# A change to a kernel

A Trainium2 kernel in raw Bass. Each change is traced through the code before it is run; then its result is given, and at the end why.

## The inputs

From the reference program:

~~~python
D_MODEL = 2048
BATCH = 1
SEQ = 512
DEPTH = 1
CHUNK = 64
EPS = 1e-6
SSM_WIDTH = D_MODEL // 4
SSM_GROUP = 16
SSM_GROUPS = SSM_WIDTH // SSM_GROUP
SSM_STATE = 64
MLSTM_WIDTH = D_MODEL - SSM_WIDTH
MLSTM_HEADS = 4
MLSTM_HEAD_DIM = MLSTM_WIDTH // MLSTM_HEADS
CONV_WIDTH = 4
PEER_HEADS = 8
PEER_QUERY_DIM = 256
PEER_NKEYS = 128
PEER_TOPK = 16
PEER_EXPERTS = PEER_NKEYS * PEER_NKEYS
PEER_TOKEN_BLOCK = 128
IN_SPLITS = (SSM_WIDTH, MLSTM_WIDTH, MLSTM_WIDTH, MLSTM_HEADS, MLSTM_HEADS, D_MODEL, D_MODEL)
IN_WIDTH = sum(IN_SPLITS)
IN_OFFSETS = tuple(int(o) for o in np.cumsum(IN_SPLITS)[:-1])
kernel_name = 'hybrid_s5_mlstm_peer_block'
~~~

The reference program's inputs, by name, type and shape:

~~~text
x: float32 [1, 512, 2048]
norm1_g: float32 [1, 2048]
w_in: float32 [1, 2048, 7688]
lam_re: float32 [1, 32, 64]
lam_im: float32 [1, 32, 64]
log_dt: float32 [1, 32]
b_re: float32 [1, 32, 64, 16]
b_im: float32 [1, 32, 64, 16]
c_re: float32 [1, 32, 16, 64]
c_im: float32 [1, 32, 16, 64]
d_skip: float32 [1, 512]
w_glu: float32 [1, 512, 4096]
conv_w: float32 [1, 4, 1536]
conv_b: float32 [1, 1536]
w_q: float32 [1, 4, 384, 384]
w_k: float32 [1, 4, 384, 384]
w_v: float32 [1, 4, 384, 384]
b_i: float32 [1, 4]
b_f: float32 [1, 4]
mh_gain: float32 [1, 1536]
mlstm_skip: float32 [1, 1536]
w_mlstm_out: float32 [1, 1536, 2048]
w_out: float32 [1, 2048, 2048]
norm2_g: float32 [1, 2048]
w_query: float32 [1, 2048, 2048]
key1: float32 [1, 8, 128, 128]
key2: float32 [1, 8, 128, 128]
expert_u: float32 [1, 16384, 2048]
expert_v: float32 [1, 16384, 2048]
norm_f_g: float32 [2048]
~~~

## The kernel

This version passes the check below. Parts that the changes do not touch are left out, as marked.

~~~python
from contextlib import ExitStack
import numpy as np
import concourse.bass as bass
from concourse import mybir
ALU = mybir.AluOpType
ACT = mybir.ActivationFunctionType
AX_X = mybir.AxisListType.X
F32 = mybir.dt.float32
F32R = mybir.dt.float32r
I32 = mybir.dt.int32
U32 = mybir.dt.uint32
P = 128
T = 512
D = 2048
KC = D // P
# ... lines 16 to 18 left out
STATE, GROUP, GROUPS = 64, 16, 32
PH, NKEY, TOPK = 8, 128, 16
EPS = 1e-6
UNIT = 2048
# ... lines 23 to 35 stand in the diff
EARLY = GROUPS_E
U_PAIR = U_DOWN + 4 * (EARLY - 1)
N_STREAM = U_PAIR + 8 * (GROUPS_E - EARLY) + 4
GROUPS_D = GROUPS_E // 2
# ... lines 40 to 45 stand in the diff
LOG2E, LN2_HI, LN2_LO = 1.4426950408889634, 0.693359375, -2.12194440e-4
ROUND = 12582912.0
# ... lines 48 to 50 left out
def build(nc, a, out_d):
    ctx = ExitStack()
    with ctx:
        base = (nc.sbuf_base + 63) // 64 * 64
        room = nc.sbuf_usable_end - base
        def S(name, shape, dt, kb):
            size = 4 * int(np.prod(shape[1:]))
            assert kb * 1024 + size <= room, (name, kb * 1024 + size, room)
            return nc.alloc_sbuf_tensor_at(name, shape, dt, offset=base + int(kb * 1024))
        def sem(name):
            return ctx.enter_context(nc.semaphore(name))
# ... lines 62 to 65 left out
        ones = S("ones", [P, P], F32, 202.75)
        ones_r = S("ones_r", [P, P], F32R, 203.25)
        ident = S("ident", [P, P], F32, 203.75)
# ... lines 69 to 74 stand in the diff
        xt = S("xt", [P, 2, T], F32, 184)
        sqf = S("sqf", [P, 2, T], F32, 192)
        sq_sum = S("sq_sum", [P, T], F32, 200)
# ... lines 78 to 146 left out
        h2 = S("h2", [P, KC, T], F32, 48)
        t_hi = S("t_hi", [P, KC, T], F32R, 96)
        t_lo = S("t_lo", [P, KC, T], F32R, 128)
# ... lines 150 to 168 left out
        slot = S("slot", [P, 3, TB, PH, TOPK], F32, 176)
        sgl = S("sgl", [P, 2, T], F32, 192)
# ... lines 171 to 190 stand in the diff
        hg = S("hg", [P, KC - FIN_V, T], F32, 148)
# ... lines 192 to 194 left out
        mm = [bank("mm0"), bank("mm1")]
        sb_ = [bank("sc0"), bank("sc1")]
        dn, st = bank("dn"), bank("st")
        pv = [bank("pv0"), bank("pv1")]
        heads_out = [pv[0], pv[1], st]
        qkv_bank = [mm[0], mm[1], sb_[0], sb_[1], mm[0], mm[1], mm[0], mm[1], mm[0], mm[1]]
        bank_parts = [b[:].rearrange("p (t a j) -> p t a j", t=2, a=2) for b in (pv[0], pv[1], sb_[0], sb_[1])]
# ... lines 202 to 207 stand in the diff
        xm_d = nc.dram_tensor("xm_d", (MC, 2, P, T), F32R).ap()
        xc_d = nc.dram_tensor("xc_d", (MC, 2, P, T), F32R).ap()
# ... lines 210 to 219 stand in the diff
        proj_done, proj_free = sem("proj_done"), sem("proj_free")
        vec_in, x_in = sem("vec_in"), [sem(f"x_in{i}") for i in range(4)]
        wif_in, craw_in = sem("wif_in"), sem("craw_in")
        const_done = sem("const_done")
        sq_done, qsum_done, ssq_done, rt_done = sem("sq_done"), sem("qsum_done"), sem("ssq_done"), sem("rt_done")
# ... lines 225 to 228 left out
        small_done, chunk_done = sem("small_done"), sem("chunk_done")
# ... lines 230 to 250 left out
        qp_done, qhi_done, qlo_done = sem("qp_done"), sem("qhi_done"), sem("qlo_done")
# ... lines 252 to 254 left out
        tr_done, trc_done = sem("tr_done"), sem("trc_done")
# ... lines 256 to 258 left out
        up_out, up_in = [sem("up_out0"), sem("up_out1")], [sem("up_in0"), sem("up_in1")]
# ... lines 260 to 271 stand in the diff
        dve_step, pool_step = sem("dve_step"), sem("pool_step")
# ... lines 273 to 277 left out
        def _(sp):
            for i in range(4):
                sp.dma_start(x[:, 4 * i:4 * i + 4, :], a["xT"][:, 4 * i:4 * i + 4, :]).then_inc(x_in[i], 16)
                if i == 0:
                    sp.dma_start(raw[:, 0, :], a["stream"][0]).then_inc(raw_in[0], 16)
            sp.dma_start(raw[:, 1, :], a["stream"][1]).then_inc(raw_in[1], 16)
            with sp.Fori(1, U_DOWN // 2) as m:
                for k in range(2):
                    sp.wait_ge(hi_done, 2 * m + k - 1)
                    sp.wait_ge(lo_done, 2 * m + k - 1)
                    sp.dma_start(raw[:, k, :], a["stream"][2 * m + k]).then_inc(raw_in[k], 16)
            gg_src = g_d.rearrange("n i (g j) t -> g i n (j t)", j=8)
            def load_down(g, v):
                sp.wait_ge(hi_done, U_DOWN + 8 * g + v - 1)
                sp.wait_ge(lo_done, U_DOWN + 8 * g + v - 1)
                sp.dma_start(raw[:, v % 2, :], a["stream"][U_DOWN + 8 * g + 4 * (v % 2) + v // 2])\
                    .then_inc(raw_in[v % 2], 16)
            for g in range(GROUPS_D - 1):
                for v in range(8):
# ... lines 297 to 301 left out
                    if v == 0:
                        sp.wait_ge(proj_done, O_UP + N_UP)
                        if g:
                            sp.wait_ge(gated_done, 8 * g)
# ... lines 306 to 312 stand in the diff
                sp.wait_ge(done, n)
                sp.dma_start(out_d[:, c0:c1, :], fin[:, c0:c1, :]).then_inc(fin_out, 16)
# ... lines 315 to 320 left out
            sp.wait_ge(fin_out, 16 * 6)
        @block.gpsimd
        def _(pool):
            n = [0]
            def step(ins):
                n[0] += 1
                ins.then_inc(pool_step, 1)
                pool.wait_ge(pool_step, n[0])
# ... lines 329 to 461 left out
            pool.wait_ge(hflo_done, MC)
# ... lines 463 to 481 stand in the diff
                pool.tensor_tensor(wlo[:, nk, :], raw[:, nk, :], whi[:, nk, :].bitcast(F32), ALU.subtract)\
                    .then_inc(lo_done, 1)
            pool.wait_ge(proj_free, O_UP)
            pool.dma_start(h2_d, h2[:]).then_inc(h2_copied, 16)
            pool.wait_ge(khi_done, 1)
            pool.wait_ge(lo_done, U_HEAD + 4)
            pool.tensor_tensor(key_lo, key_raw[:], key_hi.bitcast(F32), ALU.subtract).then_inc(klo_done, 1)
            def indices(hd):
                for r in range(2):
                    pool.wait_ge(eq_done, 2 * hd + r + 1)
                    for tb in range(TB):
                        e = eqs[r][:, tb * TOPK:(tb + 1) * TOPK, :]
                        last = pool.tensor_tensor(
                            e, e, i12[:, r, tb, :].unsqueeze(1).to_broadcast([P, TOPK, TOPK]), ALU.mult)
# ... lines 496 to 552 stand in the diff
                pool.tensor_tensor(fin[:, d, :], hg[:, d - FIN_V, :], rs[:], ALU.mult).then_inc(finp_done, 1)
        @block.scalar
        def _(act):
            def met():
                act.wait_ge(const_done, 4)
            def split_hi(m, k, free=None):
# ... lines 559 to 561 left out
                act.activation(whi[:, k, :], raw[:, k, :], ACT.Copy).then_inc(hi_done, 1)
            def next_hi(m, k, free):
                nm, nk = (m, 1) if k == 0 else (m + 1, 0)
                split_hi(nm, nk, free)
# ... lines 566 to 568 left out
            act.wait_ge(const_done, 4)
# ... lines 570 to 680 left out
            def head(h):
# ... lines 682 to 686 left out
                def weights(s):
                    act.wait_ge(en_done, 4 * h + s + 1)
                    act.activation(ex[:, s % 2, 0:T - P * s], ex[:, s % 2, 0:T - P * s], ACT.Exp).then_inc(ex_done, 1)
# ... lines 690 to 769 left out
            def norm_high(d):
# ... lines 771 to 774 left out
                else:
                    act.wait_ge(qp_done, 2)
                act.activation(t_hi[:, d, :], xt[:, d % 2, :], ACT.Copy).then_inc(ahi_done, 1)
            def first_query(k):
                act.wait_ge(qs_done, k + 1)
                act.activation(qq_hi[:, k, :], tq[:, k, :], ACT.Copy).then_inc(qhi_done, 1)
# ... lines 781 to 785 left out
            next_hi(U_HEAD // 2 + 1, 0, (qp_done, 2))
            for d in range(12, KC):
# ... lines 788 to 822 stand in the diff
                queries(hd)
                softmax_exp(hd - 1)
                ups(hd)
# ... lines 826 to 832 stand in the diff
                    for v in range(3):
# ... lines 834 to 839 stand in the diff
                    act.wait_ge(gst_out[s2], 16 * r2)
                    for s in range(4):
                        m, n = U_HOT // 2 + 2 * block_no + s // 2, 4 * block_no + s
                        next_hi(m, s % 2, (proj_done, O_UP + N_HOT + n))
                        for b in range(4):
                            act.wait_ge(hot_used, 8 + 4 * n + b + 1)
                            act.activation(gst[:, s2, :, 8 * s + 2 * b:8 * s + 2 * b + 2],
# ... lines 847 to 853 stand in the diff
                act.wait_ge(gated_done, n + 1)
                act.activation(actb[:, par, 0, v, :], gl[:, v % 2, :], ACT.Copy).then_inc(acthi_done, 1)
            with act.Fori(0, (U_DOWN - 8 - U_PLAIN) // 4) as r:
                for s in range(4):
# ... lines 858 to 870 stand in the diff
                else:
                    act.wait_ge(v_done, 16 * g + 2 * v)
                split_hi((U_DOWN + v + 1) // 2 + 4 * g, (v + 1) % 2)
            act.wait_ge(proj_done, O_UP + N_UP)
# ... lines 875 to 881 left out
            def squares(chunks):
                for d in chunks:
                    act.wait_ge(qsum_done, KC + 1 + d)
                    act.wait_ge(acct_free, d // 4 + 1)
                    act.wait_ge(v_free, 8 + 16 * (GROUPS_D - 1) + d + 1)
                    act.activation(sqf[:, d % 2, :], h2[:, d, :], ACT.Square).then_inc(sq_done, 1)
# ... lines 888 to 905 left out
        def _(dve):
            n = [0]
            def step(ins):
                n[0] += 1
                ins.then_inc(dve_step, 1)
                dve.wait_ge(dve_step, n[0])
# ... lines 912 to 927 left out
            def next_lo(m, k):
                nm, nk = (m, 1) if k == 0 else (m + 1, 0)
                split_lo(nm, nk)
# ... lines 931 to 1047 left out
            for i in range(1, 9):
                c0, s0 = ptab[:, 0, i - 1, :], ptab[:, 1, i - 1, :]
# ... lines 1050 to 1054 left out
            def conv(n, k):
# ... lines 1056 to 1060 left out
                for lag in (1, 2, 3):
                    ins = dve.scalar_tensor_tensor(o[:, lag:T], i[:, 0:T - lag], tap[3 - lag], o[:, lag:T],
# ... lines 1063 to 1161 left out
            with dve.Fori(0, SC) as c:
# ... lines 1163 to 1168 left out
                for k in range(4):
# ... lines 1170 to 1176 left out
                    for lv in range(5, 9):
# ... lines 1178 to 1183 left out
                        ins = dve.scalar_tensor_tensor(ts_[:, w:2 * w], tc_[:, 0:w], psin, dtmp[:, 1, 0:w],
# ... lines 1185 to 1252 left out
            def qkv(h, j):
                dve.wait_ge(qkv_hi_done, 10 * h + j + 1)
                src = qkv_bank[j]
                if j < 3:
                    ins = dve.tensor_tensor(q_lo[:, j, :], src[:], q_hi[:, j, :].bitcast(F32), ALU.subtract)
                elif j < 6:
                    ins = dve.scalar_tensor_tensor(k_lo[:, j - 3, :], src[:], HD ** -0.5,
                                                   k_hi[:, j - 3, :].bitcast(F32), ALU.mult, ALU.subtract)
                else:
                    ins = dve.tensor_tensor(v_lo[:, j - 6, :], src[:, 0:HD], v_hi[:, j - 6, :].bitcast(F32),
# ... lines 1263 to 1473 left out
            def gates(one, hd):
# ... lines 1475 to 1479 left out
                for r in range(2):
                    dve.wait_ge(eqm_done, 2 * hd + r + 1)
                    dve.tensor_reduce(slot[:, 1 + r, :, hd, :], eqs[r].rearrange("p (b k) a -> p b k a", b=TB),
                                      AX_X, ALU.add).then_inc(slot_done, 1)
# ... lines 1484 to 1493 left out
            gates(one, PH - 1)
            dve.wait_ge(trc_done, 3)
            dve.tensor_tensor(gate_lo[:, 0:TD], dn[:, 0:TD], gate_hi[:, 0:TD].bitcast(F32), ALU.subtract)\
# ... lines 1497 to 1513 stand in the diff
            iota_b = iota[:].unsqueeze(1).to_broadcast([P, 8, P])
            dve.wait_ge(h2_copied, 16)
            lo_cols = gate_lo[:].rearrange("p (n w) -> p n w", w=8)
            def hot_rows(n8, b):
                dve.wait_ge(hot_used, 4 * n8 + 4)
                dve.tensor_tensor(hot_j[:, b, :, :], iota_b, j_cols[:, n8, :].unsqueeze(2).to_broadcast([P, 8, P]),
                                  ALU.is_equal).then_inc(hotj_done, 1)
# ... lines 1521 to 1529 stand in the diff
                for b in range(4):
                    dve.wait_ge(gcopy_done, 4 * n8 + b + 1)
# ... lines 1532 to 1553 stand in the diff
                                  ALU.mult).then_inc(gated_done, 1)
            def act_low(par, v, n):
                dve.wait_ge(acthi_done, n + 1)
                dve.tensor_tensor(actb[:, par, 1, v, :], gl[:, v % 2, :], actb[:, par, 0, v, :].bitcast(F32),
                                  ALU.subtract).then_inc(actlo_done, 1)
            def down_lo(g, v):
                split_lo((U_DOWN + v + 1) // 2 + 4 * g, (v + 1) % 2)
            def add_down(g, q):
                for b in range(4):
                    dve.wait_ge(v_done, 16 * g + 4 * q + b + 1)
# ... lines 1564 to 1586 stand in the diff
                        dve.wait_ge(gn_in, 16 * g + 16)
                    dve.wait_ge(upn_in[v % 2], 64 * g + 16 * (v // 2) + 16)
# ... lines 1589 to 1591 left out
                        add_down(g, v // 2)
# ... lines 1593 to 1609 stand in the diff
            def add_gathered():
# ... lines 1611 to 1614 left out
            last = BATCH * (GROUPS_D - 2)
            for v in range(8):
# ... lines 1617 to 1624 stand in the diff
                    add_gathered()
                if v % 2 == 1:
                    add_down(GROUPS_D - 1, v // 2)
            dve.wait_ge(v_free, 8 + 16 * GROUPS_D)
            norm_scale(2, pv[0])
            dve.sem_inc(small_done, 1)
# ... lines 1631 to 1635 left out
        def _(pe):
            def mm3(out, lh, ll, rh, rl, start, stop):
                pe.matmul(out, lh, rh, start=start, stop=False)
                pe.matmul(out, lh, rl, start=False, stop=False)
                return pe.matmul(out, ll, rh, start=False, stop=stop)
            def w(k, c0, width=P):
                return whi[:, k, c0:c0 + width], wlo[:, k, c0:c0 + width]
            def proj(m, k, o, rh, rl, kc=KC, b=None, c0=0, wait=True):
                if wait:
                    pe.wait_ge(lo_done, 2 * m + k + 1)
                pe.wait_ge(proj_free, o - 1)
                out = mm[k if b is None else b][:]
                for d in range(kc):
                    last = mm3(out, *w(k, c0 + P * d), rh[:, d, :], rl[:, d, :], d == 0, d == kc - 1)
                last.then_inc(proj_done, 1)
# ... lines 1651 to 1845 left out
            pe.wait_ge(lo_done, U_WO + 1)
            pe.wait_ge(proj_free, O_WO - 1)
# ... lines 1848 to 1856 left out
            proj(U_HEAD // 2 - 1, 0, O_UP - 2, mg_hi, mg_lo)
            pe.wait_ge(lo_done, U_HEAD)
            pe.wait_ge(proj_free, O_UP - 2)
# ... lines 1860 to 1867 stand in the diff
                    if first and k == 0:
# ... lines 1869 to 1874 left out
                last.then_inc(qp_done, 1)
            def key_scores(hd):
                for k in range(2):
                    pe.wait_ge(qlo_done, 2 * hd + k + 1)
                    pe.wait_ge(sco_free, 4 * hd)
                    for tb in range(TB):
                        ts_, c = slice(P * tb, P * tb + P), 2 * NKEY * (tb % 2)
                        bank_ = key_bank[k][tb // 2]
                        pe.matmul(bank_[:, c:c + 2 * NKEY].rearrange("p (a j) -> p a j", a=2), qq_hi[:, k, ts_],
                                  key_both[:, :, hd, k, :], start=True, stop=False)
                        last = pe.matmul(bank_[:, c:c + NKEY], qq_lo[:, k, ts_], key_hi[:, hd, k, :],
# ... lines 1886 to 1912 stand in the diff
                    pe.wait_ge(qlo_done, 2 * PH)
                    for v in range(3):
                        for tb in range(TB - 1):
# ... lines 1916 to 1922 stand in the diff
                    m, k, n = U_HOT // 2 + 2 * r + s // 2, s % 2, 4 * r + s
# ... lines 1924 to 1930 stand in the diff
                                if v % 2 == 0:
                                    pe.wait_ge(gps_free, 4 * n + v // 2 + 1)
                                one = pe.matmul(vo[v // 2][:, 2 * P * (v % 2):2 * P * (v % 2) + 2 * P], hot_i[:, k, v, :],
                                                hot_jg[:, k, v, :, :].rearrange("p a j -> p (a j)"), start=True, stop=True)
                                if v % 2 == 1:
                                    one.then_inc(hot_used, 1)
# ... lines 1937 to 1943 stand in the diff
                if v < 2:
# ... lines 1945 to 1955 left out
            pe.wait_ge(gps_free, 4 + 16 * BLOCKS)
            pe.wait_ge(glo_done, 1)
            pe.sem_inc(v_free, 8)
            with pe.Fori(0, GROUPS_D - 1) as g:
                for v in range(8):
                    if v == 2:
                        pe.wait_ge(proj_free, O_UP + N_UP)
                    down(g, v)
            for v in range(8):
                if v == 2:
                    pe.wait_ge(acc_done, SLOTS)
                    for b in range(4):
                        pe.wait_ge(v_free, 8 + 16 * (GROUPS_D - 1) + b + 1)
# ... lines 1969 to 1973 left out
                    pe.wait_ge(acct_free, 4)
# ... lines 1975 to 1981 stand in the diff
            last.then_inc(ssq_done, 1)
# ... lines 1983 to 1985 left out
def _stream(i):
# ... lines 1987 to 1994 left out
    for h in range(HEADS):
# ... lines 1996 to 1998 left out
        b[:, 0:3 * HD], b[:, 3 * HD:5 * HD] = k.reshape(P, -1), v[:, 1:3].reshape(P, -1)
    s[U_YB:U_WO, :, 0:ML_W] = _blocks(i["w_mlstm_out"][0])
# ... lines 2001 to 2009 stand in the diff
# ... lines 2010 to 2031 left out
def _s5_tables(i):
    b_tab = np.zeros((SC + 1, P, 2, P), np.float32)
    c_tab = np.zeros((P, 2, 16, 32), np.float32)
    for g in range(GROUPS):
        c, k, half = g // 8, g // 2 % 4, g % 2
        ch, st = 32 * k + GROUP * half, STATE * half
# ... lines 2038 to 2041 left out
def kernel(**inputs):
# ... lines 2043 to 2051 left out
    keys = np.stack([i["key1"][0], i["key2"][0]], 1)
    arrays = {
# ... lines 2054 to 2059 stand in the diff
    out = nc.dram_tensor("out", (P, KC, T), F32, kind="ExternalOutput").ap()
# ... lines 2061 to 2064 left out
~~~

## The check

Each version is built for the chip and then run in the instruction-level simulator with its race detector on. The run must end, and the outputs must be finite and agree with the reference within bounds. A version can fail by a data race, a semaphore race, a deadlock, NaN or inf, wrong values, a read of memory that it has not written, or a refusal by the build. The simulator fills memory that was never written with NaN and refuses most reads of bytes that still belong to an earlier tile. The race detector takes semaphore waits and drains, with what follows from them, as order. Queue order serves between TensorE's matmuls and transposes, except in the row-tile case below; on another engine it does not order a compute instruction's write after an earlier compute instruction's read, whatever the distance. It also counts as data races, when nothing orders them, two engines on one PSUM bank and 32-partition quadrant, reads included; two matmuls from different row tiles of one tiling mode into one bank and quadrant; and two Pool instructions in which different Q7 cores both read or both write the same 16 partitions, the cores being counted from each operand's start partition. A wait on an engine's compute instruction covers its earlier compute instructions. Most reads of SBUF or PSUM bytes last written under another tensor's name are refused, padding included.

## Change 1, to the kernel above

~~~diff
--- before.py
+++ after.py
@@ -23,13 +23,14 @@
 U_SSM, U_XM, U_Z, U_GA, U_GB = 0, 4, 16, 28, 44
 U_GLU, U_QKV, U_YB, U_WO = 60, 68, 76, 92
 U_HEAD = 108
-U_FILL = U_HEAD + 6 * PH
+HEAD_UPS = 2
+U_FILL = U_HEAD + (2 + HEAD_UPS) * PH
 U_HOT = U_FILL + 4
 GROUPS_E = 32
 TD = T - P
 BLOCKS = TD // 32
 N_UP = 4 * GROUPS_E
-N_FILL, N_HOT = 4 * PH, 4 * PH + 4
+N_FILL, N_HOT = HEAD_UPS * PH, HEAD_UPS * PH + 4
 N_PLAIN = N_HOT + 4 * BLOCKS
 U_PLAIN = U_HOT + 4 * BLOCKS
 U_DOWN = U_FILL + N_UP - N_FILL
@@ -40,6 +41,8 @@
 SLOTS = PH * TOPK
 FIN_V = 11
 BATCH = 9
+HOT_DOTS = 4 * BLOCKS
+DOT_TILES = 50
 O_GLU, O_QKV, O_YB, O_WO, O_UP = 60, 92, 132, 148, 164
 V_G1, V_G2, V_GF, V_DSKIP, V_CW, V_CB, V_GAIN, V_SKIP = 0, 16, 32, 48, 52, 100, 112, 124
 V_LRE, V_LIM, V_LDT, V_BI, V_BF, N_VEC = 136, 152, 168, 184, 185, 186
@@ -69,6 +72,7 @@
         tri = S("tri", [P, P], F32, 204.25)
         iota = S("iota", [P, P], F32, 204.75)
         rs = S("rs", [P, T], F32, 205.25)
+        ident_r = S("ident_r", [P, P], F32R, 201)
         sq = S("sq", [P, 2, T], F32, 176)
         ms = S("ms", [P, T], F32, 180)
         nt = S("nt", [P, T], F32, 182)
@@ -171,20 +175,20 @@
         slot_t = S("slot_t", [P, 2, T], F32, 82)
         gate_hi = S("gate_hi", [P, T], F32R, 80)
         gate_lo = S("gate_lo", [P, T], F32, 86)
-        hot_i = S("hot_i", [P, 2, 8, P], F32R, 48)
-        hot_j = S("hot_j", [P, 2, 8, P], F32, 56)
+        hot_i = S("hot_i", [P, 2, 8, T], F32R, 96)[:, :, :, TD:T]
+        hot_j = S("hot_j", [P, 2, 8, T], F32R, 128)[:, :, :, TD:T]
         hot_jg = S("hot_jg", [P, 2, 8, 2, P], F32R, 64)
         gst = S("gst", [P, 2, P, 32], F32, 160)
         gl = S("gl", [P, 2, TD], F32, 196)
         gg = S("gg", [P, 2, 6144], F32, 80)[:, :, 0:BLOCKS * 256].rearrange("p r (n w) -> p r n w", w=256)
         actb = S("actb", [P, 2, 11264], F32R, 116)[:, :, 0:16 * TD].rearrange("p r (a j t) -> p r a j t", a=2, t=TD)
-        idx_f = S("idx_f", [P, 4, SLOTS], F32, 88)
-        tok = S("tok", [P, 1], F32, 90)
-        idx_v = S("idx_v", [P, 4, SLOTS], U32, 92)
-        idx_e = S("idx_e", [P, SLOTS], U32, 94)
-        gate3 = S("gate3", [P, SLOTS], F32, 94.5)
-        el = S("el", [P, SLOTS], F32, 95)
-        ac = S("ac", [P, SLOTS], F32, 95.5)
+        t_tok = S("t_tok", [P, D], F32, 88)
+        gu = [S(f"gu{i}", [P, D], F32, kb) for i, kb in enumerate((48, 56, 160, 168, 176, 184))]
+        idx = S("idx", [P, SLOTS], U32, 199)
+        gate3 = S("gate3", [P, SLOTS], F32, 199.5)
+        dots = S("dots", [P, SLOTS], F32, 200)
+        ac = S("ac", [P, SLOTS], F32, 200.5)
+        sq_fin = S("sq_fin", [P, T], F32, 92)
         acc = S("acc", [P, D], F32, 96)
         gv = [S(f"gv{i}", [P, D], F32, kb) for i, kb in enumerate((140, 148, 184))]
         sql = S("sql", [P, 4, T], F32, 140)
@@ -202,6 +206,7 @@
         vo = [pv[0], pv[1], sb_[0], sb_[1]]
         vo2 = [vo, [mm[0], mm[1], dn, st]]
         key_bank = [[sb_[0], sb_[1]], [dn, st]]
+        tt_bank = [sb_[0], sb_[1], st, sb_[0]]
         hsq = (hs[:, 0, :], hs[:, 1, :], hs2[:])
         eqs = (eq[:], cand[:].rearrange("p b k a -> p (b k) a"))
         spill = nc.dram_tensor("spill", (44, P, T), F32).ap()
@@ -210,10 +215,9 @@
         u_d = nc.dram_tensor("u_d", (SC, 2, P, T), F32R).ap()
         uf_d = nc.dram_tensor("uf_d", (SC, P, T), F32).ap()
         ya_d = nc.dram_tensor("ya_d", (KC, P, T), F32).ap()
-        ev_d = nc.dram_tensor("ev_d", (NKEY * NKEY, D), F32).ap()
         gates_d = nc.dram_tensor("gates_d", (3, HEADS, T), F32).ap()
         h2_d = nc.dram_tensor("h2_d", (P, KC, T), F32).ap()
-        up_d = nc.dram_tensor("up_d", (N_UP, P, T), F32).ap()
+        up_d = nc.dram_tensor("up_d", (N_UP, P, TD), F32).ap()
         g_d = nc.dram_tensor("g_d", (BLOCKS, P, P, 32), F32).ap()
         raw_in = [sem("raw_in0"), sem("raw_in1")]
         hi_done, lo_done = sem("hi_done"), sem("lo_done")
@@ -260,12 +264,13 @@
         h2_copied, g_in = sem("h2_copied"), sem("g_in")
         gated_done, acthi_done, actlo_done = sem("gated_done"), sem("acthi_done"), sem("actlo_done")
         v_done, v_free, half_done = sem("v_done"), sem("v_free"), sem("half_done")
-        el_in, ac_done, acc_done = sem("el_in"), sem("ac_done"), sem("acc_done")
-        gv_in = [sem(f"gv_in{i}") for i in range(3)]
+        row_in = [sem(f"row_in{i}") for i in range(4)]
+        dot_done, ac_done, acc_done = sem("dot_done"), sem("ac_done"), sem("acc_done")
+        plain_fills = (SLOTS - HOT_DOTS) // 4
+        row_fills = [plain_fills + HOT_DOTS // 2, plain_fills + HOT_DOTS // 2, plain_fills]
         acct_done, acct_free = sem("acct_done"), sem("acct_free")
         qc_done, qs_done = sem("qc_done"), sem("qs_done")
         gn_in, upn_in = sem("gn_in"), [sem("upn_in0"), sem("upn_in1")]
-        ev_out = sem("ev_out")
         fin_done, fin_out = sem("fin_done"), sem("fin_out")
         finp_done, hg_done = sem("finp_done"), sem("hg_done")
         sql_done = sem("sql_done")
@@ -306,7 +311,7 @@
                         sp.dma_start(gg[:, (g + 1) % 2, :, :], gg_src[g + 1]).then_inc(gn_in, 16)
                     sp.wait_ge(actlo_done, 8 * g + v + 7)
                     sp.wait_ge(up_out[v % 2], 64 * g + 16 * (v // 2) + 80)
-                    sp.dma_start(gl[:, v % 2, :], up_d[8 * g + 8 + v, :, 0:TD]).then_inc(upn_in[v % 2], 16)
+                    sp.dma_start(gl[:, v % 2, :], up_d[8 * g + 8 + v]).then_inc(upn_in[v % 2], 16)
             for v in range(8):
                 load_down(GROUPS_D - 1, v)
             def store(done, c0, c1, n):
@@ -463,19 +468,19 @@
             pool.dma_start(key_raw[:], a["keys"]).then_inc(key_in, 16)
             for b in range(2):
                 pool.dma_start(xres[:, b, :], a["xT"][:, b, :]).then_inc(xr_in[b], 16)
-            def add_square(r, d, buf, b):
+            def add_square(r, d, total, buf, b):
                 pool.wait_ge(qsum_done, (KC + 1) * r + d + 1)
                 pool.wait_ge(sq_done, KC * (r + 1) + d + 1)
-                pool.tensor_tensor(sq_sum[:], sq_sum[:], buf[:, b, :], ALU.add).then_inc(qsum_done, 1)
+                pool.tensor_tensor(total[:], total[:], buf[:, b, :], ALU.add).then_inc(qsum_done, 1)
             pool.wait_ge(pv_free, MC)
             pool.memset(sq_sum[:], 0.0).then_inc(qsum_done, 1)
             with pool.Fori(0, KC // 2 - 1) as p:
                 for b in range(2):
-                    add_square(0, 2 * p + b, sq, b)
+                    add_square(0, 2 * p + b, sq_sum, sq, b)
                     pool.wait_ge(proj_free, O_WO + 2 * p + b + 1)
                     pool.dma_start(xres[:, b, :], a["xT"][:, 2 * p + b + 2, :]).then_inc(xr_in[b], 16)
             for b in range(2):
-                add_square(0, KC - 2 + b, sq, b)
+                add_square(0, KC - 2 + b, sq_sum, sq, b)
             def next_lo(m, k):
                 nm, nk = (m, 1) if k == 0 else (m + 1, 0)
                 pool.wait_ge(hi_done, 2 * nm + nk + 1)
@@ -496,57 +501,60 @@
                     last.then_inc(eqm_done, 1)
             def head_lo(hd, units):
                 for n in units:
-                    next_lo(U_HEAD // 2 + 3 * hd + n // 2, n % 2)
-            head_lo(0, range(3, 6))
+                    next_lo(U_HEAD // 2 + 2 * hd + n // 2, n % 2)
+            head_lo(0, (3,))
             with pool.Fori(1, PH) as hd:
                 head_lo(hd, (0, 1))
                 indices(hd - 1)
-                head_lo(hd, (2, 3, 4, 5))
+                head_lo(hd, (2, 3))
             next_lo(U_FILL // 2, 0)
             indices(PH - 1)
             for jj in (1, 2, 3):
                 next_lo((U_FILL + jj) // 2, jj % 2)
+            def row_dots(s):
+                b = s % 2 if s < HOT_DOTS else 2 + (s - HOT_DOTS) % 4
+                pool.indirect_dma_start(gu[b][:], None, a["eu"],
+                                        bass.IndirectOffsetOnAxis(ap=idx[:, s:s + 1], axis=0))\
+                    .then_inc(row_in[b if b < 2 else b - 2], 16)
+            pool.wait_ge(small_done, 2)
+            pool.wait_ge(trc_done, 7)
+            row_dots(0)
+            row_dots(1)
+            for s in range(HOT_DOTS):
+                next_lo((U_HOT + s) // 2, s % 2)
+                if s < HOT_DOTS - 2:
+                    pool.wait_ge(dot_done, s + 1)
+                    row_dots(s + 2)
             pool.wait_ge(hot_used, 8 + 16 * BLOCKS)
-            pool.dma_start(h2[:], h2_d).then_inc(h2_copied, 16)
             for b in range(2):
                 pool.wait_ge(gst_out[b], 16 * (BLOCKS // 2))
+            for s in range(HOT_DOTS, SLOTS):
+                pool.wait_ge(dot_done, s - 3 if s >= HOT_DOTS + 4 else min(s - 1, HOT_DOTS))
+                row_dots(s)
+            pool.dma_start(h2[:], h2_d).then_inc(h2_copied, 16)
+            pool.wait_ge(dot_done, SLOTS)
             gg_src = g_d.rearrange("n i (g j) t -> g i n (j t)", j=8)
             pool.dma_start(gg[:, 0, :, :], gg_src[0]).then_inc(g_in, 16)
             def load_up(n, k):
                 pool.wait_ge(up_out[k], 16 * (n // 2) + 16)
-                pool.dma_start(gl[:, k, :], up_d[n, :, 0:TD]).then_inc(up_in[k], 16)
+                pool.dma_start(gl[:, k, :], up_d[n]).then_inc(up_in[k], 16)
             for v in range(8):
                 if v >= 2:
                     pool.wait_ge(actlo_done, v - 1)
                 load_up(v, v % 2)
             pool.wait_ge(proj_done, O_UP + N_UP)
-            pool.wait_ge(small_done, 2)
-            pool.wait_ge(ev_out, 16 * N_UP)
-            ups_flat = up_d.rearrange("n p (t o) -> (n p t) o", o=1)
-            def activations(b):
-                for s in range(BATCH * b, min(BATCH * (b + 1), SLOTS)):
-                    pool.indirect_dma_start(el[:, s:s + 1], None, ups_flat,
-                                            bass.IndirectOffsetOnAxis(ap=idx_e[:, s:s + 1], axis=0)).then_inc(el_in, 16)
             def rows(s):
                 if s >= 3:
                     pool.wait_ge(acc_done, s - 2)
-                pool.indirect_dma_start(gv[s % 3][:], None, ev_d,
-                                        bass.IndirectOffsetOnAxis(ap=idx_v[:, 0, s:s + 1], axis=0))\
-                    .then_inc(gv_in[s % 3], 16)
-            for s in range(3):
-                rows(s)
-            for k in range(2):
-                pool.wait_ge(up_out[k], 16 * (N_UP // 2))
-            activations(0)
-            for s in range(3, SLOTS):
-                if s % BATCH == 3:
-                    pool.wait_ge(ac_done, s // BATCH + 1)
-                    activations(s // BATCH + 1)
+                pool.indirect_dma_start(gv[s % 3][:], None, a["ev"],
+                                        bass.IndirectOffsetOnAxis(ap=idx[:, s:s + 1], axis=0))\
+                    .then_inc(row_in[s % 3], 16)
+            for s in range(SLOTS):
                 rows(s)
             pool.wait_ge(gated_done, N_UP)
-            pool.memset(sq_sum[:], 0.0).then_inc(qsum_done, 1)
+            pool.memset(sq_fin[:], 0.0).then_inc(qsum_done, 1)
             for d in range(KC - 4):
-                add_square(1, d, sqf, d % 2)
+                add_square(1, d, sq_fin, sqf, d % 2)
             pool.wait_ge(small_done, 3)
             for d in range(FIN_V, KC):
                 pool.wait_ge(hg_done, d - FIN_V + 1)
@@ -788,35 +796,30 @@
                 norm_high(d)
             for k in range(2):
                 first_query(k)
-            ev_dst = ev_d.rearrange("(g i j) (q c) -> g q i j c", i=P, j=4, q=4)
-            def gather_rows(g, q):
-                act.dma_start(ev_dst[g, q], a["stream"][U_DOWN + 4 * g + q].rearrange("i (j c) -> i j c", j=4))\
-                    .then_inc(ev_out, 16)
             def stored_up(half, k):
                 n = 2 * half + k
                 act.wait_ge(proj_done, O_UP + n + 1)
                 act.wait_ge(up_out[k], 16 * half)
-                act.activation(sgl[:, k, :], mm[k][:], ACT.Gelu_apprx_tanh).then_inc(proj_free, 1)
+                act.activation(sgl[:, k, 0:TD], mm[k][:, 0:TD], ACT.Gelu_apprx_tanh).then_inc(proj_free, 1)
                 act.wait_ge(proj_free, O_UP + n + 1)
-                act.dma_start(up_d[n], sgl[:, k, :]).then_inc(up_out[k], 16)
+                act.dma_start(up_d[n], sgl[:, k, 0:TD]).then_inc(up_out[k], 16)
             def queries(hd):
-                m = U_HEAD // 2 + 3 * hd
-                for k in range(2):
-                    next_hi(m, k, (proj_done, O_UP + 4 * hd) if k == 0 else (qp_done, 2 * hd + 1))
+                m = U_HEAD // 2 + 2 * hd
+                for k in range(2):
+                    next_hi(m, k, (proj_done, O_UP + 2 * hd) if k == 0 else (qp_done, 2 * hd + 1))
                     act.wait_ge(qp_done, 2 * hd + k + 1)
                     act.wait_ge(sco_done, 2 * hd)
                     act.activation(qq_hi[:, k, :], pv[k][:], ACT.Copy).then_inc(qhi_done, 1)
             def ups(hd, first=False):
-                m = U_HEAD // 2 + 3 * hd
-                for jj in range(4):
+                m = U_HEAD // 2 + 2 * hd
+                for jj in range(HEAD_UPS):
                     if jj or not first:
-                        next_hi(m + 1 + jj // 2, jj % 2,
-                                (qp_done, 2 * hd + 2) if jj == 0 else (proj_done, O_UP + 4 * hd + jj))
-                    stored_up(2 * hd + jj // 2, jj % 2)
-                    gather_rows(hd, jj)
+                        next_hi(m + 1, jj, (qp_done, 2 * hd + 2) if jj == 0 else (proj_done, O_UP + 2 * hd + 1))
+                    stored_up(hd, jj)
             def softmax_exp(hd):
                 act.wait_ge(gsub_done, hd + 1)
                 act.activation(ge[:], ge[:], ACT.Exp).then_inc(gexp_done, 1)
+            act.activation(ident_r[:], ident[:], ACT.Copy).then_inc(const_done, 1)
             act.wait_ge(klo_done, 1)
             ups(0, first=True)
             with act.Fori(1, PH) as hd:
@@ -826,7 +829,6 @@
             for jj in range(4):
                 next_hi((U_FILL + jj) // 2, jj % 2, (proj_done, O_UP + N_FILL + jj))
                 stored_up((N_FILL + jj) // 2, jj % 2)
-                gather_rows(PH, jj)
                 if jj == 1:
                     softmax_exp(PH - 1)
                 if jj == 2:
@@ -834,6 +836,12 @@
                         act.wait_ge(tr_done, v + 1)
                         act.activation(gate_hi[:, 0:TD] if v == 0 else slot_t[:, v - 1, 0:TD],
                                        (dn, pv[0], pv[1])[v][:, 0:TD], ACT.Copy).then_inc(trc_done, 1)
+                    for q in range(3):
+                        act.wait_ge(tr_done, 3 + q + 1)
+                        act.activation(t_tok[:, T * q:T * q + T], tt_bank[q][:], ACT.Copy).then_inc(trc_done, 1)
+                if jj == 3:
+                    act.wait_ge(tr_done, 7)
+                    act.activation(t_tok[:, 3 * T:D], tt_bank[3][:], ACT.Copy).then_inc(trc_done, 1)
             with act.Fori(0, BLOCKS // 2) as r2:
                 for s2 in range(2):
                     block_no = 2 * r2 + s2
@@ -847,7 +855,6 @@
                                            bank_parts[b][:, :, 0, :].rearrange("p t j -> p j t"), ACT.Copy)\
                                 .then_inc(gcopy_done, 1)
                         stored_up(N_HOT // 2 + 2 * block_no + s // 2, s % 2)
-                        gather_rows(N_HOT // 4 + block_no, s)
                     act.wait_ge(gps_free, 4 + 16 * block_no + 16)
                     act.dma_start(g_d[block_no], gst[:, s2, :, :]).then_inc(gst_out[s2], 16)
             def act_high(par, v, n):
@@ -858,13 +865,14 @@
                     m, k = U_PLAIN // 2 + 2 * r + s // 2, s % 2
                     next_hi(m, k, (proj_done, O_UP + N_FILL - U_FILL + 2 * m + k))
                     stored_up(m - (U_FILL - N_FILL) // 2, k)
-                    gather_rows(N_PLAIN // 4 + r, s)
             for v in range(8):
                 m, k = U_DOWN // 2 - 4 + v // 2, v % 2
                 next_hi(m, k, (proj_done, O_UP + N_FILL - U_FILL + 2 * m + k))
                 stored_up(m - (U_FILL - N_FILL) // 2, k)
-                gather_rows(GROUPS_E - 2 + v // 4, v % 4)
                 act_high(1, v, v)
+                if v == 1:
+                    act.wait_ge(dot_done, SLOTS)
+                    act.activation(dots[:], dots[:], ACT.Gelu_apprx_tanh).then_inc(ac_done, 1)
             def down_hi(g, v):
                 if v % 2 == 1:
                     act.wait_ge(half_done, 4 * g + v // 2 + 1)
@@ -1497,17 +1505,7 @@
                 .then_inc(glo_done, 1)
             dve.wait_ge(slot_done, 2 * PH)
             gate_g, i_g, j_g = (slot[:, v, TB - 1, :, :].rearrange("p h k -> p (h k)") for v in range(3))
-            step(dve.tensor_tensor(idx_f[:, 0, :], iota[:], ident[:], ALU.mult))
-            step(dve.tensor_reduce(tok[:], idx_f[:, 0, :], AX_X, ALU.add))
-            step(dve.tensor_scalar(tok[:], tok[:], float(TD), None, ALU.add))
-            step(dve.scalar_tensor_tensor(idx_f[:, 0, :], j_g, float(NKEY), i_g, ALU.mult, ALU.add))
-            dve.scalar_tensor_tensor(idx_e[:], idx_f[:, 0, :], float(T), tok[:].to_broadcast([P, SLOTS]),
-                                     ALU.mult, ALU.add)
-            step(dve.tensor_scalar(idx_f[:, 1, :], j_g, 1.5, 0.25, ALU.subtract, ALU.mult))
-            step(dve.tensor_scalar(idx_f[:, 1, :], idx_f[:, 1, :], ROUND, None, ALU.add))
-            step(dve.tensor_scalar(idx_f[:, 1, :], idx_f[:, 1, :], -ROUND, None, ALU.add))
-            step(dve.scalar_tensor_tensor(idx_f[:, 2, :], idx_f[:, 1, :], 508.0, j_g, ALU.mult, ALU.add))
-            dve.scalar_tensor_tensor(idx_v[:, 0, :], i_g, 4.0, idx_f[:, 2, :], ALU.mult, ALU.add)
+            dve.scalar_tensor_tensor(idx[:], i_g, float(NKEY), j_g, ALU.mult, ALU.add)
             dve.tensor_copy(gate3[:], gate_g).then_inc(small_done, 1)
             i_cols, j_cols = (slot_t[:, v, :].rearrange("p (n w) -> p n w", w=8) for v in range(2))
             g_cols = gate_hi[:].bitcast(F32).rearrange("p (n w) -> p n w", w=8)
@@ -1521,9 +1519,9 @@
                 dve.tensor_tensor(hot_i[:, b, :, :], iota_b, i_cols[:, n8, :].unsqueeze(2).to_broadcast([P, 8, P]),
                                   ALU.is_equal)
                 dve.wait_ge(hotj_done, n8 + 1)
-                dve.tensor_tensor(hot_jg[:, b, :, 0, :], hot_j[:, b, :, :],
+                dve.tensor_tensor(hot_jg[:, b, :, 0, :], hot_j[:, b, :, :].bitcast(F32),
                                   g_cols[:, n8, :].unsqueeze(2).to_broadcast([P, 8, P]), ALU.mult)
-                dve.tensor_tensor(hot_jg[:, b, :, 1, :], hot_j[:, b, :, :],
+                dve.tensor_tensor(hot_jg[:, b, :, 1, :], hot_j[:, b, :, :].bitcast(F32),
                                   lo_cols[:, n8, :].unsqueeze(2).to_broadcast([P, 8, P]), ALU.mult)\
                     .then_inc(hot_done, 1)
             def gather(n8, s2, s):
@@ -1532,22 +1530,25 @@
                     part = gst[:, s2, :, 8 * s + 2 * b:8 * s + 2 * b + 2]
                     dve.tensor_tensor(part, part, bank_parts[b][:, :, 1, :].rearrange("p t j -> p j t"), ALU.add)\
                         .then_inc(gps_free, 1)
+            def dot(s):
+                if s < HOT_DOTS:
+                    b, filled, fill = s % 2, row_in[s % 2], s // 2 + 1
+                else:
+                    q = (s - HOT_DOTS) % 4
+                    b, filled, fill = 2 + q, row_in[q], (s - HOT_DOTS) // 4 + 1 + (HOT_DOTS // 2 if q < 2 else 0)
+                dve.wait_ge(filled, 16 * fill)
+                dve.tensor_tensor_reduce(gu[b][:], gu[b][:], t_tok[:], 1.0, 0.0, ALU.mult, ALU.add,
+                                         dot_cols[:, s, :]).then_inc(dot_done, 1)
+            dot_cols = dots[:].rearrange("p (s o) -> p s o", o=1)
             dve.sem_inc(gps_free, 4)
             dve.wait_ge(glo_done, 1)
-            dve.wait_ge(lo_done, U_HOT + 1)
+            dve.wait_ge(trc_done, 7)
             hot_rows(0, 0)
-            with dve.Fori(0, BLOCKS // 2 - 1) as r:
-                for i in range(8):
-                    m = U_HOT // 2 + 4 * r + i // 2
-                    next_lo(m, i % 2)
-                    hot_rows(8 * r + i + 1, (i + 1) % 2)
-                    gather(8 * r + i, i // 4, i % 4)
-            for i in range(8):
-                r = BLOCKS // 2 - 1
-                next_lo(U_HOT // 2 + 4 * r + i // 2, i % 2)
-                if i < 7:
-                    hot_rows(8 * r + i + 1, (i + 1) % 2)
-                gather(8 * r + i, i // 4, i % 4)
+            for at in range(HOT_DOTS):
+                if at < HOT_DOTS - 1:
+                    hot_rows(at + 1, (at + 1) % 2)
+                gather(at, at // 4 % 2, at % 4)
+                dot(at)
             def gate(par, v, n):
                 g3 = gl[:, v % 2, :].rearrange("p (n t) -> p n t", n=BLOCKS)
                 dve.tensor_tensor(g3, g3, gg[:, par, :, :].rearrange("p n (j t) -> p n j t", j=8)[:, :, v, :],
@@ -1564,23 +1565,17 @@
                     dve.tensor_tensor(h2[:, 4 * q + b, 0:TD], h2[:, 4 * q + b, 0:TD], vo2[q % 2][b][:, 0:TD],
                                       ALU.add).then_inc(v_free, 1)
             def weigh(s, b, fill, first=False):
-                dve.wait_ge(gv_in[b], 16 * fill)
+                dve.wait_ge(row_in[b], 16 * row_fills[b] + 16 * fill)
                 if first:
                     dve.tensor_scalar(acc[:], gv[b][:], ac[:, 0:1], None, ALU.mult).then_inc(acc_done, 1)
                 else:
                     dve.wait_ge(acc_done, s)
                     dve.scalar_tensor_tensor(acc[:], gv[b][:], ac_cols[:, s, :], acc[:], ALU.mult, ALU.add)\
                         .then_inc(acc_done, 1)
-            def weights(s0, n, upto):
-                dve.wait_ge(el_in, 16 * upto)
-                dve.tensor_tensor(ac[:, bass.ds(s0, n)], el[:, bass.ds(s0, n)], gate3[:, bass.ds(s0, n)], ALU.mult)\
-                    .then_inc(ac_done, 1)
             ac_cols = ac[:].rearrange("p (s o) -> p s o", o=1)
             def down_group(g, slots, peeled=False):
                 if slots:
                     dve.wait_ge(gn_in, 16 * g + 16)
-                    weights(BATCH * (g - 1), BATCH, BATCH * g)
-                    dve.wait_ge(ac_done, g)
                 for v in range(8):
                     down_lo(g, v)
                     if v == 0 and not slots:
@@ -1593,17 +1588,25 @@
                     if slots:
                         for c in (range(2) if v == 0 else range(v + 1, v + 2)):
                             weigh(BATCH * (g - 1) + c, c % 3, 3 * (g - 1) + c // 3 + 1, peeled and c == 0)
-            with dve.Fori(U_PLAIN // 2, U_DOWN // 2 - 4) as m:
-                for k in range(2):
-                    next_lo(m, k)
+            dve.wait_ge(lo_done, U_PLAIN + 1)
+            s = HOT_DOTS
+            for at in range(U_DOWN - 8 - U_PLAIN):
+                next_lo((U_PLAIN + at) // 2, at % 2)
+                while s < min(SLOTS, HOT_DOTS + (SLOTS - HOT_DOTS) * (at + 1) // DOT_TILES):
+                    dot(s)
+                    s += 1
+            assert s == SLOTS
             dve.wait_ge(g_in, 16)
             for v in range(8):
                 next_lo(U_DOWN // 2 - 4 + v // 2, v % 2)
                 dve.wait_ge(up_in[v % 2], 16 * (v // 2) + 16)
                 gate(0, v, v)
                 act_low(1, v, v)
+            dve.wait_ge(ac_done, 1)
+            dve.tensor_tensor(ac[:], dots[:], gate3[:], ALU.mult).then_inc(ac_done, 1)
             dve.wait_ge(h2_copied, 32)
             down_group(0, False)
+            dve.wait_ge(ac_done, 2)
             down_group(1, True, peeled=True)
             with dve.Fori(2, GROUPS_D - 1) as g:
                 down_group(g, True)
@@ -1617,8 +1620,6 @@
                 if v < 7:
                     down_lo(GROUPS_D - 1, v)
                 if v == 0:
-                    weights(last, SLOTS - last, SLOTS)
-                    dve.wait_ge(ac_done, GROUPS_D - 1)
                     for s in range(last, SLOTS):
                         weigh(s, s % 3, s // 3 + 1)
                 if v == 2:
@@ -1860,8 +1861,16 @@
             for d in range(KC - 1):
                 output_chunk(1, d).then_inc(u3_done, 1)
             output_chunk(1, KC - 1).then_inc(proj_done, 1)
+            def up_chunk(k, d):
+                return mm3(mm[k][:, 0:TD], *w(k, P * d), t_hi[:, d, 0:TD], t_lo[:, d, 0:TD], d == 0, d == KC - 1)
+            def up_tile(m, k, n):
+                pe.wait_ge(lo_done, 2 * m + k + 1)
+                pe.wait_ge(proj_free, O_UP + n - 1)
+                for d in range(KC):
+                    last = up_chunk(k, d)
+                last.then_inc(proj_done, 1)
             def query(hd, k, first=False):
-                pe.wait_ge(lo_done, U_HEAD + 6 * hd + k + 1)
+                pe.wait_ge(lo_done, U_HEAD + 4 * hd + k + 1)
                 if not first:
                     pe.wait_ge(qlo_done, 2 * hd)
                 for d in range(KC):
@@ -1886,27 +1895,30 @@
                                          start=False, stop=True)
                     last.then_inc(sco_done, 1)
             def head_up(hd, jj):
-                proj(U_HEAD // 2 + 3 * hd + 1 + jj // 2, jj % 2, O_UP + 4 * hd + jj, t_hi, t_lo)
+                up_tile(U_HEAD // 2 + 2 * hd + 1, jj, 2 * hd + jj)
             query(0, 0, first=True)
             query(0, 1, first=True)
             pe.wait_ge(lo_done, U_HEAD + 3)
             pe.wait_ge(proj_free, O_UP - 1)
             for d in range(KC):
                 pe.wait_ge(alo_done[d % 2], KC + KC // 2 + d // 2 + 1)
-                last = mm3(mm[0][:], *w(0, P * d), t_hi[:, d, :], t_lo[:, d, :], d == 0, d == KC - 1)
+                last = up_chunk(0, d)
             last.then_inc(proj_done, 1)
             head_up(0, 1)
             pe.wait_ge(klo_done, 1)
             key_scores(0)
-            for jj in (2, 3):
-                head_up(0, jj)
             with pe.Fori(1, PH) as hd:
                 for k in range(2):
                     query(hd, k)
                 head_up(hd, 0)
                 key_scores(hd)
-                for jj in (1, 2, 3):
-                    head_up(hd, jj)
+                head_up(hd, 1)
+            def token_rows(q):
+                for d in range(4 * q, 4 * q + 4):
+                    out = tt_bank[q][:, P * (d % 4):P * (d % 4) + P]
+                    pe.matmul(out, t_hi[:, d, TD:T], ident_r[:], start=True, stop=False)
+                    last = pe.matmul(out, t_lo[:, d, TD:T], ident_r[:], start=False, stop=True)
+                last.then_inc(tr_done, 1)
             for jj in range(4):
                 if jj == 3:
                     pe.wait_ge(slot_done, 2 * PH)
@@ -1916,7 +1928,13 @@
                             last = pe.transpose((dn, pv[0], pv[1])[v][:, P * tb:P * tb + P],
                                                 slot[:, v, tb, :, :].rearrange("p h k -> p (h k)"), ident[:])
                         last.then_inc(tr_done, 1)
-                proj((U_FILL + jj) // 2, jj % 2, O_UP + N_FILL + jj, t_hi, t_lo)
+                    pe.wait_ge(const_done, 6)
+                    for q in range(3):
+                        token_rows(q)
+                up_tile((U_FILL + jj) // 2, jj % 2, N_FILL + jj)
+            pe.wait_ge(trc_done, 4)
+            token_rows(3)
+            pe.wait_ge(trc_done, 7)
             pe.sem_inc(hot_used, 8)
             with pe.Fori(0, BLOCKS) as r:
                 for s in range(4):
@@ -1924,7 +1942,7 @@
                     pe.wait_ge(lo_done, 2 * m + k + 1)
                     pe.wait_ge(proj_free, O_UP + N_HOT + n - 1)
                     for d in range(KC):
-                        last = mm3(mm[k][:], *w(k, P * d), t_hi[:, d, :], t_lo[:, d, :], d == 0, d == KC - 1)
+                        last = up_chunk(k, d)
                         if d == 7:
                             pe.wait_ge(hot_done, n + 1)
                             for v in range(8):
@@ -1937,7 +1955,7 @@
                     last.then_inc(proj_done, 1)
             with pe.Fori(U_PLAIN // 2, U_DOWN // 2) as m:
                 for k in range(2):
-                    proj(m, k, O_UP + N_FILL - U_FILL + 2 * m + k, t_hi, t_lo)
+                    up_tile(m, k, N_FILL - U_FILL + 2 * m + k)
             def down(g, v):
                 q, h, k = v // 2, v % 2, v % 2
                 pe.wait_ge(lo_done, U_DOWN + 8 * g + v + 1)
@@ -1975,7 +1993,7 @@
                 down(GROUPS_D - 1, v)
             pe.wait_ge(qsum_done, (KC + 1) + 1 + KC - 4)
             pe.wait_ge(v_free, 8 + 16 * (GROUPS_D - 1) + 12)
-            pe.matmul(pv[0][:], ones[:], sq_sum[:], start=True, stop=False)
+            pe.matmul(pv[0][:], ones[:], sq_fin[:], start=True, stop=False)
             for d in range(4):
                 pe.wait_ge(sql_done, d + 1)
                 last = pe.matmul(pv[0][:], ones[:], sql[:, d, :], start=False, stop=(d == 3))
@@ -2001,9 +2019,9 @@
     s[U_WO:U_HEAD] = _blocks(i["w_out"][0])
     up = i["expert_u"][0].reshape(P, P, KC, P).transpose(1, 3, 2, 0).reshape(P, P, UNIT)
     down = i["expert_v"][0].reshape(P, GROUPS_E, 4, 4, 512).transpose(1, 3, 0, 2, 4).reshape(4 * GROUPS_E, P, UNIT)
-    heads = s[U_HEAD:U_FILL].reshape(PH, 6, P, UNIT)
+    heads = s[U_HEAD:U_FILL].reshape(PH, 2 + HEAD_UPS, P, UNIT)
     heads[:, 0:2] = _blocks(i["w_query"][0]).reshape(PH, 2, P, UNIT)
-    heads[:, 2:6] = up[0:N_FILL].reshape(PH, 4, P, UNIT)
+    heads[:, 2:] = up[0:N_FILL].reshape(PH, HEAD_UPS, P, UNIT)
     s[U_FILL:U_DOWN] = up[N_FILL:4 * EARLY]
     s[U_DOWN:U_PAIR] = down[0:4 * (EARLY - 1)]
     s[U_PAIR:N_STREAM - 4:2] = up[4 * EARLY:]
@@ -2054,6 +2072,7 @@
         "xT": np.ascontiguousarray(i["x"][0].reshape(T, KC, P).transpose(2, 1, 0)),
         "stream": _stream(i), "vecs": _vectors(i), "wif": wif, "b_tab": b_tab, "c_tab": c_tab,
         "keys": np.ascontiguousarray(keys.transpose(3, 0, 1, 2)),
+        "eu": np.ascontiguousarray(i["expert_u"][0]), "ev": np.ascontiguousarray(i["expert_v"][0]),
     }
     nc = _bacc.Bacc("TRN2", target_bir_lowering=False, num_devices=1)
     args = {n: nc.dram_tensor(n, v.shape, F32, kind="ExternalInput").ap() for n, v in arrays.items()}
~~~

### Trace

1. Diff, in order.
- Constants: HEAD_UPS=2, so U_FILL=140, U_HOT=144, N_FILL=16, N_HOT=20, U_PLAIN=192, N_PLAIN=68. U_DOWN=140+128-16=252, as before. HOT_DOTS=48, DOT_TILES=50.
- Buffers: `ident_r` at 201. `hot_i`/`hot_j` become views of columns 384:512 over `t_hi` (96) and `t_lo` (128). `t_tok` at 88, six `gu` at 48, 56, 160, 168, 176, 184. `idx`, `gate3`, `dots`, `ac` at 199 to 201, `sq_fin` at 92.
- PSUM: `tt_bank`. DRAM: `ev_d` goes, `up_d` narrows to TD.
- Semaphores: `row_in[4]` and `dot_done` replace `gv_in`, `el_in`, `ev_out`.
- SP: `gl` load from the narrowed `up_d`. Pool: splits hot units, gathers rows of `eu`, later rows of `ev`.
- ACT: two ups per head, `ident_r`, four `t_tok` copies, one gelu over `dots`.
- DVE: `idx`, unrolled hot loop with `dot`, one `ac` multiply.
- PE: `up_tile` on TD columns, `token_rows`. Host: stream layout, `eu`, `ev`.

2. Unit numbering. Pool's `next_lo(U_HEAD // 2 + 2 * hd + n // 2, n % 2)` makes unit 108+4hd+n+1: head 0 gives 112, head 1 gives 113 to 116, head 7 gives 137 to 140. Fill gives 141 to 144, and the hot loop 145 to 192. DVE resumes at 193 after `dve.wait_ge(lo_done, U_PLAIN + 1)`, which is 193 completed units, so the two engines' increments are ordered. DVE's 52 plain steps end at 244 and its eight tail steps at 252. No unit is skipped.

3. ACT's slot frees. Unit 108+4hd+3 takes slot 1, last used by query k=1: `(qp_done, 2 * hd + 2)`. Unit +4 takes slot 0, last used by up 0: `O_UP + 2 * hd + 1`. Unit 145+n reuses the slot of unit 143+n, tile 19+n, count 20+n = N_HOT+n. In the plain part tile = unit-124, matching `N_FILL - U_FILL + 2 * m + k`. These close.

4. Can the hot loop lock up? Pool step s waits `dot_done` at s+1. Dot s follows gather s, which needs PE tile s on unit 144+s, split at Pool step s-1 (or in the fill for s=0). `hot_rows(at+1)` waits `hot_used` at 4at+8, which is the initial 8 plus four for each of tiles 0 to at-1. No cycle. In the plain part DVE does its own splits while Pool issues rows, with s=52 waiting for dot 48 (49). The schedule `48+80*(at+1)//50` reaches 128 at at=49, inside 52 steps.

5. `row_in` counts. row_in[0] and [1] get 24 hot fills and 20 plain, row_in[2] gets 20: `row_fills` is 44, 44, 20. Row 48 shares row_in[0] with row 46 and waits for dot_done 47; row 49 waits for 48. Two fills are never in flight on one of these semaphores. The `rows` part waits `acc_done` at s-2 before reuse, and starts after `dot_done` 128. Closed.

6. `hot_i` over `t_hi`: up tiles read only 0:TD, and the last readers of TD:T are the queries and `token_rows`. DVE waits `trc_done` 7, which follows `tr_done` 7 on PE. Closed. Token layout: column d*128+p of `t_tok` is feature d*128+p, as in `xT`, so it matches rows of `expert_u`. Four accumulation groups share each `tt_bank`, each finished before the next `start=True`; the Trainium skill's PSUM page says that clears bits, not data. The fourth group reuses sb_[0] after `trc_done` 4, which is the three copies into `gate_hi` and `slot_t` and the first token copy. `const_done` 6 needs five increments besides ident_r's; the lines making them are left out.

7. Low addresses. `gu[0]` and `gu[1]` occupy 48 to 64 KiB. `h2 = S("h2", [P, KC, T], F32, 48)` is 16*512*4 = 32 KiB, 48 to 80. Earlier Pool issues `pool.dma_start(h2_d, h2[:]).then_inc(h2_copied, 16)`, which reads that range. Question: is that read known finished when `row_dots(0)` writes `gu[0]`?
Before the change the first occupants of 48 to 64 were `hot_i` and `hot_j`, written by DVE after `dve.wait_ge(h2_copied, 16)`. Now Pool's row DMA is the writer. Its waits are `pool.wait_ge(small_done, 2)` and `pool.wait_ge(trc_done, 7)`.
- `small_done` is raised by `dve.tensor_copy(gate3[:], gate_g).then_inc(small_done, 1)`. DVE's `h2_copied` wait stands after it, at `iota_b`, so it is not covered.
- `trc_done` 7 comes from ACT after `tr_done` 7. PE's way there, from the fill tiles on, waits `slot_done`, `qlo_done`, `const_done`, `lo_done`, `proj_free`, `trc_done`; none of these printed lines waits `h2_copied`.
- Pool's code after the `h2_d` DMA is printed without a gap up to `row_dots`: it waits `khi_done`, `lo_done`, `eq_done`, `hi_done`, never `h2_copied`.
Both DMAs are issued from Pool, but the Trainium skill's DMA page says that DMAs through the same engine or queue are not ordered and names the completion semaphore as the ordering available. So the read of `h2` and the write of `gu[0]` have no printed order. Parts of DVE's head code are left out; the printed DVE wait directly before the old writers is the only one visible at 16.

8. Upper addresses. gu[2..5] cover 160 to 192, over `gst`; Pool waits `hot_used` 200 and both `gst_out` at 96. `t_tok` (88 to 96) meets gg's first half (80 to 92); Pool waits `dot_done` SLOTS before loading gg. `actb` par 1 (160 to 184) is written after `gated_done`, whose DVE instruction follows all dots. `gv` 0 and 1 lie on `t_lo`, guarded by `proj_done` at O_UP+N_UP. The reload of `h2` over `gu` comes after dot_done 124, and its read of `h2_d` is covered through `hot_used`, `hot_done` and DVE's `h2_copied` wait. These close, so only the first two row gathers are exposed.

9. Weights. ACT waits `dot_done` 128, applies gelu, raises `ac_done` to 1; DVE multiplies and waits 2 before `down_group(1, ...)`. `idx` = 128*i+j is at most 16383, exact in fp32. `sq_fin` at 92 to 94 is beyond gg's 92 and is zeroed after `gated_done` N_UP. Closed.

10. Weighing. Counts, units and other reuses hold. The fault found is the missing order between the copy of `h2` to `h2_d` and the gathers into `gu[0]` and `gu[1]`. In time the copy has long ended, so values would be right, but a detector that goes by semaphores would report it. Left-out DVE waits might still order it. The forecast is a data race.

Verdict before the run: it fails with a data race (chance of passing: 30 in 100).

### Result

The version passed the check.

## Why change 1 passed

A near version failed with a semaphore race:

~~~text
SemaphoreRace: Pool (I-1856) increments semaphore 230:row_in1 from 384 to 400 and is not ordered after DVE (I-8055)'s wait for it >= 384, which can be met by Pool (I-1843) (incremented it to 384) and also by this update: on hardware the wait may pass after either.
~~~

From that version to this one:

~~~diff
--- before.py
+++ after.py
@@ -530,6 +530,5 @@
                 pool.wait_ge(gst_out[b], 16 * (BLOCKS // 2))
             for s in range(HOT_DOTS, SLOTS):
-                if s >= HOT_DOTS + 4:
-                    pool.wait_ge(dot_done, s - 3)
+                pool.wait_ge(dot_done, s - 3 if s >= HOT_DOTS + 4 else min(s - 1, HOT_DOTS))
                 row_dots(s)
             pool.dma_start(h2[:], h2_d).then_inc(h2_copied, 16)
~~~

Most fragile place: the handover of `row_in[0]` and `row_in[1]` from the hot rows to the plain rows. Row 47 is the 24th fill of `row_in[1]`, and `dot(47)` waits for 16*24 = 384. Row 49 goes to `gu[3]` but raises the same semaphore, to 400.

`pool.wait_ge(dot_done, s - 3 if s >= HOT_DOTS + 4 else min(s - 1, HOT_DOTS))` holds row 49 until `dot_done` is 48, so until `dot(47)` is past its wait. Row 48 waits for 47, rows 50 and 51 for 48.

The near version had no such wait for rows 48 to 51. Its message shows the result: `row_in1` goes from 384 to 400, unordered after DVE's wait for 384. The waits on `hot_used` and `gst_out` do not help, since `gather` of tile 47 stands before `dot(47)` on DVE. They do cover `dot(46)`, which likely explains why `row_in1`, not `row_in0`, was named. The deciding rule, that an increment a wait did not count must be ordered after that wait or after the increments it counted, fits the message. The DMA page gives the chip's reason: one semaphore per in-flight slot.

What ordered the copy of `h2` before the first gathers is not pinned by the run.

The trace in hindsight. Step 7 went wrong. It took "DMAs through the same engine or queue are not ordered" as deciding for `pool.dma_start(h2_d, h2[:])` before `row_dots(0)`. The hazard there is a write after a read. The same DMA section says that within one queue of one engine, when a later descriptor completes, an earlier one has finished reading, though not writing. That difference was not checked, nor whether both DMAs put a given partition on the same SDMA engine.

The step also treated a missing printed wait as a finding while the head code of DVE and ACT is partly left out; step 10 admitted this and still ranked it as the fault. The checker reported no such race; the printed code does not show by what order.

Step 5 was right and held the decisive point: "row 49 waits for 48".

To carry over. When gathers into new buffers reuse the semaphores of an earlier phase, check that the first fill of the new phase waits for the consumer that passed the last wait of the old one, or for the increments which that wait counted, not merely for an instruction before that consumer. For two DMAs on one queue, tell a write after a read from a read after a write before citing the ordering rule.
